# A change to a kernel

A Trainium2 kernel in Tile for eight cores. Each change is traced through the code before it is run; then its result is given, and at the end why.

## The inputs

From the reference program:

~~~python
D_MODEL = 1024
BATCH = 1
SEQ = 512
DEPTH = 2
DIFF_HEADS = 4
DIFF_DH = 64
DIFF_DV = 2 * DIFF_DH
DIFF_QK = DIFF_HEADS * 2 * DIFF_DH
DIFF_WIDTH = DIFF_HEADS * DIFF_DV
ROPE_THETA = 500000.0
ROPE_DIMS = DIFF_DH // 4
Q_BLOCK = 128
CONV_CH = D_MODEL - DIFF_WIDTH
CONV_WIDTH = 3
RET_HEADS = 4
RET_DK = D_MODEL // RET_HEADS
RET_DV = 2 * RET_DK
RET_QK = RET_HEADS * RET_DK
RET_VW = RET_HEADS * RET_DV
RET_CHUNK = 128
RET_ROPE_THETA = 10000.0
D_FF = ((8 * D_MODEL // 3 + 127) // 128) * 128
EVEN_IN = 2 * DIFF_QK + DIFF_WIDTH + 3 * CONV_CH
ODD_IN = 2 * RET_QK + 2 * RET_VW
N_EVEN = (DEPTH + 1) // 2
N_ODD = DEPTH // 2
DEEPNORM_ALPHA = (2.0 * DEPTH) ** 0.25
DEEPNORM_BETA = (8.0 * DEPTH) ** -0.25
LN_EPS = 1e-5
NEG_INF = -1e30
kernel_name = "hybrid_diffattn_shortconv_retention_macaron"
~~~

The reference program's inputs, by name, type and shape, before any split over the cores:

~~~text
x: bfloat16 [1, 512, 1024]
ln_g: bfloat16 [2, 3, 1024]
ln_b: bfloat16 [2, 3, 1024]
ffn_w_in: bfloat16 [2, 2, 1024, 5632]
ffn_w_out: bfloat16 [2, 2, 2816, 1024]
even_w_in: bfloat16 [1, 1024, 3072]
even_w_out: bfloat16 [1, 1024, 1024]
diff_lambda: bfloat16 [1, 4, 64]
diff_norm_g: bfloat16 [1, 128]
conv_w: bfloat16 [1, 3, 512]
odd_w_in: bfloat16 [1, 1024, 6144]
odd_w_out: bfloat16 [1, 2048, 1024]
ret_norm_g: bfloat16 [1, 2048]
~~~

## The kernel

This version passes the check below. Lines that stand in the diff are not repeated here, as marked.

~~~python
import math
import numpy as np
import ml_dtypes
import concourse.bass as bass
from concourse import mybir
F32 = mybir.dt.float32
I32 = mybir.dt.int32
BF = mybir.dt.bfloat16
O = mybir.AluOpType
A = mybir.ActivationFunctionType
X = mybir.AxisListType.X
G = [list(range(8))]
S = 4
FF = 352
ALPHA = 4.0 ** 0.25
EPS = 1e-5
LAMBDA_INIT = 0.8 - 0.6 * math.exp(-0.3 * 0)
SLOT = 1040
def input_shard_spec():
    return {"ffn_w_out": (None, None, ("core_a", "core_b", "hbm"), None)}
def _tables():
    bf = ml_dtypes.bfloat16
    t = {}
    t["ident"] = np.eye(128, dtype=np.float32).astype(bf)
    q = np.arange(128)
    t["tri"] = np.where(q[None, :] <= q[:, None], 0.0, -1e30).astype(bf)
    sel = (np.arange(128)[:, None] % 16 == np.arange(16)[None, :]).astype(np.float32)
    t["sel"] = np.concatenate([sel, 0.5 * sel], 1).astype(bf)
    t["ones"] = np.concatenate([np.full((128, 128), 1.0 / 1024), np.ones((128, 1))], 1).astype(bf)
    r, tt = np.arange(128) // 16, np.arange(128) % 16
    t["pair"] = ((r[:, None] // 2 == r[None, :] // 2) & (tt[:, None] == tt[None, :])).astype(np.float32).__truediv__(512).astype(bf)
    perm = np.zeros((128, 128), np.float32)
    pos = np.arange(512, dtype=np.float32)
    inv = np.exp(np.float32(-math.log(500000.0)) * np.arange(8, dtype=np.float32) * np.float32(2.0 / 16))
    ang = (pos[:, None] * inv[None, :].astype(np.float32)).astype(np.float64)
    ce, se = np.ones((128, 512)), np.zeros((128, 512))
    for b in (0, 64):
        for i in range(8):
            perm[b + 8 + i, b + i] = -1.0
            perm[b + i, b + 8 + i] = 1.0
            for o in (0, 8):
                ce[b + o + i] = np.cos(ang[:, i])
                se[b + o + i] = np.sin(ang[:, i])
    t["perm"] = perm.astype(bf)
    t["ecs"] = np.concatenate([ce, se], 1).astype(np.float32)
    inv = np.exp(np.float32(-math.log(10000.0)) * np.arange(128, dtype=np.float32) * np.float32(2.0 / 256))
    ang = (pos[None, :] * inv[:, None].astype(np.float32)).astype(np.float64)
    t["ocs"] = np.concatenate([np.cos(ang), np.sin(ang)], 1).astype(np.float32)
    d = np.arange(512)[None, :] - np.arange(128)[:, None]
    dec = []
    for h in range(4):
        lg = math.log1p(-2.0 ** (-5.0 - h))
        dec.append(np.where(d >= 0, np.exp(lg * np.maximum(d, 0)), 0.0) / 16.0)
    t["decay"] = np.concatenate(dec, 0).astype(np.float32)
    return t
def kernel(tc, ins, outs):
    nc = tc.nc
    out = outs[0]
    dram = {k: nc.inline_tensor(v, name=f"tab_{k}") for k, v in _tables().items()}
    pid = nc.sync.partition_id()
    pv = nc.vector.partition_id()
    hd = pid // 2
    half = pid % 2
    oth = nc.s_assert_within(pid + 1 - 2 * half, 0, 7)
    with tc.sbuf_pool(name="const", bufs=1) as cst, \
         tc.sbuf_pool(name="weights", bufs=1) as wp, \
         tc.sbuf_pool(name="state", bufs=1) as stp, \
         tc.sbuf_pool(name="work", bufs=2) as wk, \
# ... lines 69 to 76 stand in the diff
        xin = [ysend[s][:, 0:1024] for s in range(S)]
        win, wout = {}, {}
        def alloc_w(f):
            win[f] = wp.tile([128, 8, 2, 384], BF, name=f"win{f}", tag="win", bufs=3)
            wout[f] = wp.tile([128, 3, 1024], BF, name=f"wout{f}", tag="wout", bufs=3)
            nc.gpsimd.memset(win[f][:, :, :, FF:384], 0.0)
        for f in range(3):
            alloc_w(f)
        def load_win(f, cs):
# ... lines 86 to 159 stand in the diff
        xo = [stp.tile([128, 8, 16], BF, name=f"xo{s}") for s in range(S)]
        for s in range(S):
            nc.gpsimd.memset(ysend[s][:, 1024:SLOT], 0.0)
        neglam = cst.tile([128, 1], F32, name="neglam")
        gvs = cst.tile([128, 1], F32, name="gvs")
        cwf = cst.tile([128, 3], F32, name="cwf")
        ngf = cst.tile([128, 2], F32, name="ngf")
        lng = cst.tile([128, 2, 6, 8], F32, name="lng")
        lab = cst.tile([128, 6, 8], F32, name="lab")
        def prep_ln():
            tp = psA([128, 96], "lnT", BF)
            for i in range(2):
                nc.tensor.transpose(tp[:, i * 48:(i + 1) * 48], lnraw[:, i, :], ident[0:48, 0:48])
            nc.vector.tensor_copy(lng[:].rearrange("p i k c -> p (i k c)"), tp[:])
            nc.vector.tensor_scalar(lab[:], lng[:, 1], ALPHA, None, O.mult)
        def prep_even():
            lp = cst.tile([1, 2, 64], F32, name="lp")
            ls = cst.tile([1, 2], F32, name="ls")
            l1 = cst.tile([1, 1], F32, name="l1")
            on1 = cst.tile([1, 128], F32, name="on1")
            nc.vector.memset(on1[:], 1.0)
            lv = lamr[:].rearrange("o (a b) f -> o a b f", b=2)
            nc.vector.tensor_tensor(lp[:], lv[:, :, 0, :], lv[:, :, 1, :], O.mult)
            nc.vector.reduce_sum(ls[:], lp[:], axis=X)
            nc.scalar.activation(ls[:], ls[:], A.Exp)
            nc.vector.tensor_tensor(l1[:], ls[:, 1:2], ls[:, 0:1], O.subtract)
            nc.vector.tensor_scalar(l1[:], l1[:], -LAMBDA_INIT, None, O.add)
            lb = psA([128, 1], "lamb")
            nc.tensor.matmul(lb[:], on1[:], l1[:], start=True, stop=True)
            nc.vector.tensor_copy(neglam[:], lb[:])
            nc.vector.tensor_scalar(gvs[0:64, :], gv[0:64, :], 1.0 - LAMBDA_INIT, None, O.mult)
            nc.vector.tensor_copy(cwf[64:128, :], cw[64:128, :])
            nc.vector.tensor_scalar(wE[:, :, 0:128], wE[:, :, 0:128], 0.125, None, O.mult)
        def prep_odd():
            nc.vector.tensor_copy(ngf[:], ng[:])
            sm = cst.tile([128, 2, 8], F32, name="wvsum")
            mean = cst.tile([128, 8], F32, name="wvmean")
            nc.vector.reduce_sum(sm[:, 0, :], wO[:, :, 768:1024], axis=X)
            nc.vector.reduce_sum(sm[:, 1, :], wOv[:], axis=X)
            nc.vector.tensor_tensor(mean[:], sm[:, 0, :], sm[:, 1, :], O.add)
            nc.vector.tensor_scalar(mean[:], mean[:], -1.0 / 512, None, O.mult)
            for c in range(8):
                nc.scalar.activation(wO[:, c, 768:1024], wO[:, c, 768:1024], A.Identity, bias=mean[:, c:c + 1])
        def rsqrt(v, shape, tag):
            y = wk.tile(shape, F32, name=f"rs_y{tag}")
            t = wk.tile(shape, F32, name=f"rs_t{tag}")
            nc.vector.tensor_scalar(y[:].bitcast(I32), v.bitcast(I32), -0.5, float(0x5F1FFFF9), O.mult, O.add)
            for k, c in ((0.703952253, 0.703952253 * 2.38924456), (0.5, 1.5)):
                nc.vector.tensor_tensor(t[:], y[:], v, O.mult)
                nc.vector.scalar_tensor_tensor(t[:], t[:], -k, y[:], O.mult, O.mult)
                nc.vector.scalar_tensor_tensor(y[:], t[:], c, y[:], O.add, O.mult)
            return y
        def packed(s):
            xc = wk.tile([128, 8, 128], BF, name="xc", bufs=1)
# ... lines 214 to 222 stand in the diff
                    [(c, i, m) for i in range(2) for m in range(3) for c in range(8)]
            for c, i, m in order:
                first = c == 0 and (m == 0 or not c_outer)
# ... lines 226 to 237 stand in the diff
        def exchange(k, s, scale_half, odd=False, last=False):
            w = SLOT if odd else 1024
            with tc.collective(replica_groups=G, shared_outs=[slots[s][:]], sems=1, stream=f"a{s}") as cc:
# ... lines 241 to 246 stand in the diff
                for b in range(2):
                    mm(zp[:, 192:193], pair[:], slots[s][:, 1024 + b:1025 + b], b == 0, b == 1)
# ... lines 249 to 265 stand in the diff
            v = wk.tile([128, 16], F32, name="var")
            nc.scalar.activation(msq[:], zp[:, 128:144], A.Square)
            nc.vector.tensor_tensor(v[:], zp[:, 144:160], msq[:], O.subtract)
            nc.vector.tensor_scalar(v[:], v[:], 0.0, EPS, O.max, O.add)
            rstd = rsqrt(v[:], [128, 16], "16")
            bc = [128, 8, 16]
            t1 = wk.tile(bc, F32, name="t1")
            nc.vector.tensor_tensor(t1[:], z[:], zp[:, 128:144].unsqueeze(1).to_broadcast(bc), O.subtract)
            nc.vector.tensor_tensor(t1[:], t1[:], lng[:, 0, k, :].unsqueeze(2).to_broadcast(bc), O.mult)
            t2 = wk.tile(bc, F32, name="t2")
            nc.vector.tensor_tensor(t2[:], t1[:], rstd[:].unsqueeze(1).to_broadcast(bc), O.mult)
            nc.vector.tensor_tensor(xo[s][:], t2[:], lng[:, 1, k, :].unsqueeze(2).to_broadcast(bc), O.add)
            if not last:
                with tc.collective(replica_groups=G, shared_outs=[xT[s][:]], sems=1, stream=f"g{s}") as cc:
                    inc = cc.remote_dma_broadcast_einops(xT[s][:].rearrange("p r c t -> p r (c t)"),
# ... lines 281 to 288 stand in the diff
                rows = wk.tile([16, 1024], BF, name="rows", bufs=1)
                nc.scalar.copy(rows[:, 0:512], tp[:, 0:512])
                nc.vector.tensor_copy(rows[:, 512:1024], tp[:, 512:1024])
                fin = slots[s]
                with tc.collective(replica_groups=G, shared_outs=[fin[:]], sems=1, stream=f"g{s}") as cc:
                    inc = cc.remote_dma_broadcast_einops(fin[:, 0:1024], rows[:], remote_sem=cc.sems[0], repeat="R t f -> S (R t) f")
                    cc.wait_inc(cc.sems[0], inc, acquire=[fin[:]])
                nc.sync.dma_start(out=out[0, s * 128:(s + 1) * 128, :], in_=fin[:, 0:1024])
        kE = stp.tile([128, 512], BF, name="kE")
        vE = stp.tile([128, S, 128], BF, name="vE")
        uE = stp.tile([128, 514], F32, name="uE")
        nc.gpsimd.memset(uE[64:128, 0:2], 0.0)
# ... lines 301 to 314 stand in the diff
            nc.scalar.copy(vE[:, s, :], vp[:, 0, :])
            bc = [128, 2, 128]
            r1 = wk.tile(bc, F32, name="r1")
# ... lines 318 to 340 stand in the diff
                mm(sc[:, 0:nk], qr[rows, :], kE[rows, 0:nk], True, False)
                mm(sc[:, t0:nk], ident[:], tri[:], False, True)
# ... lines 343 to 370 stand in the diff
            evac_y(y, s)
        kO = stp.tile([128, 2, 512], BF, name="kO")
        vO = stp.tile([128, S, 256], BF, name="vO")
# ... lines 374 to 380 stand in the diff
            gp = psA([128, 512], "gv")
# ... lines 382 to 388 stand in the diff
            cb = ocs[:, t0:nk].unsqueeze(1).to_broadcast(bc)
            sb = ocs[:, 512 + t0:512 + nk].unsqueeze(1).to_broadcast(bc)
            r1 = wk.tile(bc, F32, name="q1", bufs=1)
# ... lines 392 to 412 stand in the diff
                    d = s - kb
# ... lines 414 to 422 stand in the diff
            nc.vector.tensor_copy(ysend[s][:, 1024:1025], ssp[:])
            nc.vector.tensor_tensor(ysend[s][:, 1025:1026], ssp[:], ysend[s][:, 1024:1025], O.subtract)
            y = ps.tile([128, 1024], F32, name="y", tag="Y", bufs=1)
            for n in range(2):
# ... lines 427 to 433 stand in the diff
            for hf, eng in ((0, nc.scalar.copy), (1, nc.vector.tensor_copy)):
# ... lines 435 to 462 stand in the diff
~~~

## The check

Each version is built for the chip and then run in the instruction-level simulator with its race detector on. The run must end, and the outputs must be finite and agree with the reference within bounds. A version can fail by a data race, a semaphore race, a deadlock, NaN or inf, wrong values, a read of memory that it has not written, or a refusal by the build. The simulator fills memory that was never written with NaN and refuses most reads of bytes that still belong to an earlier tile. Tile gives a tile its slot at its first write; tiles of one tag take their slots in the order in which the code first writes them, while other ready work may be reordered; a deadlock over slots is found when the kernel is built.

## Change 1, to the kernel above

~~~diff
--- before.py
+++ after.py
@@ -69,8 +69,9 @@
          tc.psum_pool(name="ps", bufs=1) as ps:
         def psA(shape, name, dt=F32):
             return ps.tile(shape, dt, name=name, tag="A", bufs=4)
+        last_mm = [None]
         def mm(o, l, r, start, stop):
-            nc.tensor.matmul(o, l, r, start=start, stop=stop)
+            last_mm[0] = nc.tensor.matmul(o, l, r, start=start, stop=stop)
         ident = cst.tile([128, 128], BF, name="ident")
         nc.sync.dma_start(out=ident[:], in_=dram["ident"][:])
         ysend = [stp.tile([128, SLOT], BF, name=f"ysend{s}") for s in range(S)]
@@ -86,74 +87,94 @@
             l, j = divmod(f, 2)
             for u in range(2):
                 src = ins["ffn_w_in"][l, j, cs.start * 128:cs.stop * 128, bass.ds(pid * FF + u * 2816, FF)]
-                nc.sync.dma_start(out=win[f][:, cs, u, 0:FF], in_=src.rearrange("(c p) f -> p c f", p=128))
+                dma(win[f][:, cs, u, 0:FF], src.rearrange("(c p) f -> p c f", p=128))
         def load_wout(f):
             l, j = divmod(f, 2)
             src = ins["ffn_w_out"][l, j]
-            nc.sync.dma_start(out=wout[f][:, 0:2, :], in_=src[0:256, :].rearrange("(m p) f -> p m f", p=128))
-            nc.sync.dma_start(out=wout[f][0:96, 2, :], in_=src[256:352, :])
-        nc.sync.dma_start(out=xin[0], in_=ins["x"][0, 0:128, :])
-        load_win(0, slice(0, 2))
-        nc.sync.dma_start(out=xin[1], in_=ins["x"][0, 128:256, :])
-        load_win(0, slice(2, 4))
-        nc.sync.dma_start(out=xin[2], in_=ins["x"][0, 256:384, :])
-        load_win(0, slice(4, 6))
-        nc.sync.dma_start(out=xin[3], in_=ins["x"][0, 384:512, :])
-        load_win(0, slice(6, 8))
-        load_wout(0)
-        def const(name, shape, dt):
-            t = cst.tile(shape, dt, name=f"c_{name}")
-            nc.sync.dma_start(out=t[:], in_=dram[name][:])
-            return t
-        sel = const("sel", [128, 32], BF)
-        ones = const("ones", [128, 129], BF)
+            dma(wout[f][:, 0:2, :], src[0:256, :].rearrange("(m p) f -> p m f", p=128))
+            dma(wout[f][0:96, 2, :], src[256:352, :])
+        pace = [None]
+        def dma(o, i):
+            d = nc.sync.dma_start(out=o, in_=i)
+            if pace[0] is not None:
+                tc.add_manual_dep(d.ins, pace[0].ins.name,
+                                  mybir.DependencyInfo(mybir.DependencyClass.Sync, mybir.DependencyReason.DATA),
+                                  reason="spread the loads")
+        def load_x(s):
+            dma(xin[s], ins["x"][0, s * 128:(s + 1) * 128, :])
+        const_t = {}
+        for name, shape, dt in (("sel", [128, 32], BF), ("ones", [128, 129], BF), ("ecs", [128, 1024], F32),
+                                ("perm", [128, 128], BF), ("tri", [128, 128], BF), ("ocs", [128, 1024], F32),
+                                ("pair", [128, 128], BF)):
+            const_t[name] = cst.tile(shape, dt, name=f"c_{name}")
+        sel, ones, ecs, perm, tri, ocs, pair = (const_t[n] for n in ("sel", "ones", "ecs", "perm", "tri", "ocs", "pair"))
+        def const(name):
+            dma(const_t[name][:], dram[name][:])
         lnraw = cst.tile([48, 2, 128], BF, name="lnraw")
-        nc.sync.dma_start(out=lnraw[:, 0, :], in_=ins["ln_g"].rearrange("d l (c p) -> (d l c) p", p=128))
-        nc.sync.dma_start(out=lnraw[:, 1, :], in_=ins["ln_b"].rearrange("d l (c p) -> (d l c) p", p=128))
+        def load_ln():
+            dma(lnraw[:, 0, :], ins["ln_g"].rearrange("d l (c p) -> (d l c) p", p=128))
+            dma(lnraw[:, 1, :], ins["ln_b"].rearrange("d l (c p) -> (d l c) p", p=128))
         wE = wp.tile([128, 8, 640], BF, name="wE")
         nc.gpsimd.memset(wE[:, :, 384:448], 0.0)
         ew = ins["even_w_in"][0].rearrange("(c p) f -> p c f", p=128)
-        nc.sync.dma_start(out=wE[:, :, 0:128], in_=ew[:, :, bass.ds(hd * 128, 128)])
-        nc.sync.dma_start(out=wE[:, :, 128:256], in_=ew[:, :, bass.ds(hd * 128 + 512, 128)])
-        nc.sync.dma_start(out=wE[:, :, 256:320], in_=ew[:, :, bass.ds(pid * 64 + 2560, 64)])
-        nc.sync.dma_start(out=wE[:, :, 320:384], in_=ew[:, :, bass.ds(pid * 64 + 2048, 64)])
-        nc.sync.dma_start(out=wE[:, :, 448:512], in_=ew[:, :, bass.ds(pid * 64 + 1536, 64)])
-        nc.sync.dma_start(out=wE[:, :, 512:576], in_=ew[:, :, bass.ds(pid * 64 + 1024, 64)])
-        nc.sync.dma_start(out=wE[:, :, 576:640], in_=ew[:, :, bass.ds(oth * 64 + 1024, 64)])
         wEo = wp.tile([128, 1024], BF, name="wEo")
-        nc.sync.dma_start(out=wEo[0:64, :], in_=ins["even_w_out"][0, bass.ds(pid * 64, 64), :])
-        nc.sync.dma_start(out=wEo[64:128, :], in_=ins["even_w_out"][0, bass.ds(pid * 64 + 512, 64), :])
-        ecs = const("ecs", [128, 1024], F32)
-        perm = const("perm", [128, 128], BF)
-        tri = const("tri", [128, 128], BF)
         cw = cst.tile([128, 3], BF, name="cw")
         gv = cst.tile([128, 1], BF, name="gv")
         lamr = cst.tile([1, 4, 64], BF, name="lamr")
-        with nc.allow_non_contiguous_dma(reason="small per-channel vectors"):
-            nc.sync.dma_start(out=cw[64:128, :], in_=ins["conv_w"][0, :, bass.ds(pid * 64, 64)].rearrange("k p -> p k"))
-            nc.sync.dma_start(out=gv[0:64, :], in_=ins["diff_norm_g"][:, bass.ds(half * 64, 64)].rearrange("o p -> p o"))
-        nc.sync.dma_start(out=lamr[:], in_=ins["diff_lambda"][:])
-        load_win(1, slice(0, 8))
-        load_wout(1)
-        load_win(2, slice(0, 8))
-        load_wout(2)
+        def load_even_small():
+            with nc.allow_non_contiguous_dma(reason="small per-channel vectors"):
+                dma(cw[64:128, :], ins["conv_w"][0, :, bass.ds(pid * 64, 64)].rearrange("k p -> p k"))
+                dma(gv[0:64, :], ins["diff_norm_g"][:, bass.ds(half * 64, 64)].rearrange("o p -> p o"))
+            dma(lamr[:], ins["diff_lambda"][:])
         wO = wp.tile([128, 8, 1024], BF, name="wO")
         wOv = wp.tile([128, 8, 256], BF, name="wOv")
         wOo = wp.tile([128, 2, 1024], BF, name="wOo")
         ow = ins["odd_w_in"][0].rearrange("(c p) f -> p c f", p=128)
-        nc.sync.dma_start(out=wO[:, :, 768:1024], in_=ow[:, :, bass.ds(pid * 256 + 2048, 256)])
-        nc.sync.dma_start(out=wOv[:], in_=ow[:, :, bass.ds(oth * 256 + 2048, 256)])
-        nc.sync.dma_start(out=wO[:, :, 0:256], in_=ow[:, :, bass.ds(hd * 256, 256)])
-        nc.sync.dma_start(out=wO[:, :, 256:512], in_=ow[:, :, bass.ds(hd * 256 + 1024, 256)])
-        nc.sync.dma_start(out=wO[:, :, 512:768], in_=ow[:, :, bass.ds(pid * 256 + 4096, 256)])
-        nc.sync.dma_start(out=wOo[:], in_=ins["odd_w_out"][0, bass.ds(pid * 256, 256), :].rearrange("(j p) f -> p j f", p=128))
-        ocs = const("ocs", [128, 1024], F32)
-        pair = const("pair", [128, 128], BF)
         decay = cst.tile([128, 512], F32, name="decay")
-        nc.sync.dma_start(out=decay[:], in_=dram["decay"][bass.ds(hd * 128, 128), :])
         ng = cst.tile([128, 2], BF, name="ng")
-        with nc.allow_non_contiguous_dma(reason="small per-channel vectors"):
-            nc.sync.dma_start(out=ng[:], in_=ins["ret_norm_g"][:, bass.ds(pid * 256, 256)].rearrange("o (j p) -> p (o j)", p=128))
+        def load_odd_small():
+            dma(decay[:], dram["decay"][bass.ds(hd * 128, 128), :])
+            with nc.allow_non_contiguous_dma(reason="small per-channel vectors"):
+                dma(ng[:], ins["ret_norm_g"][:, bass.ds(pid * 256, 256)].rearrange("o (j p) -> p (o j)", p=128))
+        load_x(0)
+        for c in range(0, 8, 2):
+            load_win(0, slice(c, c + 2))
+        load_x(1)
+        const("sel"), const("ones"), load_ln()
+        load_wout(0)
+        load_x(2)
+        load_x(3)
+        MB = 1.0 / (1 << 20)
+        queue = []
+        sent = [0]
+        def later(nbytes, f, *args):
+            queue.append((nbytes, lambda: f(*args)))
+        for o, src in ((0, hd * 128), (128, hd * 128 + 512), (256, pid * 64 + 2560), (320, pid * 64 + 2048),
+                       (448, pid * 64 + 1536), (512, pid * 64 + 1024), (576, oth * 64 + 1024)):
+            w = 128 if o < 256 else 64
+            later(2 * 1024 * w * 2, dma, wE[:, :, o:o + w], ew[:, :, bass.ds(src, w)])
+        later(1 << 17, const, "perm"), later(1 << 15, const, "tri")
+        later(1 << 16, load_even_small)
+        later(1 << 18, lambda: dma(ecs[:, 0:512], dram["ecs"][:, 0:512]))
+        later(1 << 18, lambda: dma(ecs[:, 512:1024], dram["ecs"][:, 512:1024]))
+        later(1 << 17, lambda: dma(wEo[0:64, :], ins["even_w_out"][0, bass.ds(pid * 64, 64), :]))
+        later(1 << 17, lambda: dma(wEo[64:128, :], ins["even_w_out"][0, bass.ds(pid * 64 + 512, 64), :]))
+        def later_ffn(f):
+            for c in range(0, 8, 2):
+                later(360448, load_win, f, slice(c, c + 2))
+            later(720896, load_wout, f)
+        later_ffn(1)
+        for h in (slice(0, 4), slice(4, 8)):
+            later(1 << 18, dma, wO[:, h, 768:1024], ow[:, h, bass.ds(pid * 256 + 2048, 256)])
+            later(1 << 18, dma, wOv[:, h, :], ow[:, h, bass.ds(oth * 256 + 2048, 256)])
+        later_ffn(2)
+        for o, src in ((0, hd * 256), (256, hd * 256 + 1024), (512, pid * 256 + 4096)):
+            for h in (slice(0, 4), slice(4, 8)):
+                later(1 << 18, dma, wO[:, h, o:o + 256], ow[:, h, bass.ds(src, 256)])
+        later(1 << 18, const, "ocs"), later(1 << 15, const, "pair")
+        later(1 << 18, load_odd_small)
+        later(1 << 19, lambda: dma(wOo[:], ins["odd_w_out"][0, bass.ds(pid * 256, 256), :].rearrange("(j p) f -> p j f", p=128)))
+        later_ffn(3)
         xT = [stp.tile([128, 8, 8, 16], BF, name=f"xT{s}") for s in range(S)]
         xa = [stp.tile([128, 8, 16], F32, name=f"xa{s}") for s in range(S)]
         slots = [stp.tile([128, SLOT], BF, name=f"slots{s}") for s in range(S)]
@@ -214,9 +235,11 @@
             nc.vector.tensor_copy(xc[:].rearrange("p c (r t) -> p c r t", r=8), xT[s][:].rearrange("p r c t -> p c r t"))
             return xc
         def evac_y(y, s):
-            nc.scalar.copy(ysend[s][:, 0:512], y[:, 0:512])
-            nc.vector.tensor_copy(ysend[s][:, 512:1024], y[:, 512:1024])
+            for n in range(2):
+                nc.scalar.copy(ysend[s][:, n * 512:(n + 1) * 512], y[:, n * 512:(n + 1) * 512])
+        done = {}
         def ffn(f, s, c_outer=False):
+            yield lat[s], 3200, 700, None
             g = psA([128, 3, 128], "gate")
             u = psA([128, 3, 128], "up")
             order = [(c, i, m) for c in range(8) for i in range(2) for m in range(3)] if c_outer else \
@@ -226,12 +249,14 @@
                 final = c == 7 and (m == 2 or not c_outer)
                 mm((g, u)[i][:, m, :], win[f][:, c, i, m * 128:(m + 1) * 128], xT[s][:, :, c, :], first, final)
             sg = wk.tile([128, 3, 128], F32, name="sg")
-            hT = wk.tile([128, 3, 128], BF, name="hT")
+            hT = wk.tile([128, 3, 128], BF, name=f"hT{s}", tag=f"m1{s}", bufs=1)
             nc.scalar.activation(sg[:], g[:], A.Silu)
-            nc.vector.tensor_tensor(hT[:], u[:], sg[:], O.mult)
+            for m in range(3):
+                nc.vector.tensor_tensor(hT[:, m, :], u[:, m, :], sg[:, m, :], O.mult)
+            yield 500, 1600, 0, None
             y = ps.tile([128, 1024], F32, name="y", tag="Y", bufs=1)
-            for n in range(2):
-                for m in range(3):
+            for m in range(3):
+                for n in range(2):
                     k = 128 if m < 2 else 96
                     mm(y[:, n * 512:(n + 1) * 512], hT[0:k, m, :], wout[f][0:k, m, n * 512:(n + 1) * 512], m == 0, m == 2)
             evac_y(y, s)
@@ -241,6 +266,7 @@
                 inc = cc.remote_dma_broadcast_einops(slots[s][:, 0:w], ysend[s][:, 0:w], remote_sem=cc.sems[0],
                                                      rearrange="R (S t) f -> S (R t) f")
                 cc.wait_inc(cc.sems[0], inc, acquire=[slots[s][:]])
+            yield 3500, 150, 2300 if odd else 450, None
             zp = ps.tile([128, 512], F32, name="zp", tag="Z", bufs=2)
             sl = sel[:, 16:32] if scale_half else sel[:, 0:16]
             if odd:
@@ -249,17 +275,19 @@
                 v = wk.tile([128, 1], F32, name="rv")
                 nc.vector.tensor_scalar(v[:], zp[:, 192:193], EPS, None, O.add)
                 rs = rsqrt(v[:], [128, 1], "1")
-                sels = wk.tile([128, 16], BF, name="sels")
+                sels = wk.tile([128, 16], BF, name=f"sels{s}", tag=f"sels{s}", bufs=1)
                 nc.vector.tensor_scalar(sels[:], sl, rs[:], None, O.mult)
                 sl = sels[:]
+                yield 2300, 150, 450, None
             for c in range(8):
                 mm(zp[:, c * 16:(c + 1) * 16], slots[s][:, c * 128:(c + 1) * 128], sl, True, True)
             zv = zp[:, 0:128].rearrange("p (c t) -> p c t", c=8)
-            zz = wk.tile([128, 8, 2, 16], BF, name="zz")
-            z = wk.tile([128, 8, 16], F32, name="z")
+            zz = wk.tile([128, 8, 2, 16], BF, name=f"zz{s}", tag=f"zz{s}", bufs=1)
+            z = wk.tile([128, 8, 16], F32, name=f"z{s}", tag=f"z{s}", bufs=1)
             nc.vector.tensor_tensor(zz[:, :, 0, :], zv, xa[s][:], O.add)
+            nc.scalar.activation(zz[:, :, 1, :], zz[:, :, 0, :], A.Square)
             nc.vector.tensor_tensor(z[:], zv, xa[s][:], O.add)
-            nc.scalar.activation(zz[:, :, 1, :], zz[:, :, 0, :], A.Square)
+            yield 1000, 280, 2800, None
             for c in range(8):
                 mm(zp[:, 128:160], ones[:, 0:128], zz[:, c, :, :].rearrange("p a t -> p (a t)"), c == 0, c == 7)
             msq = wk.tile([128, 16], F32, name="msq")
@@ -281,8 +309,10 @@
                                                          xo[s][:].rearrange("p c t -> p (c t)"),
                                                          remote_sem=cc.sems[0], repeat="R p f -> S p R f")
                     cc.wait_inc(cc.sems[0], inc, acquire=[xT[s][:]])
+                lat[s] = 6500
                 nc.vector.scalar_tensor_tensor(xa[s][:], t2[:], ALPHA, lab[:, k, :].unsqueeze(2).to_broadcast(bc), O.mult, O.add)
             else:
+                yield 3500, 150, 600, None
                 tp = psA([16, 1024], "outT", BF)
                 for c in range(8):
                     nc.tensor.transpose(tp[:, c * 128:(c + 1) * 128], xo[s][:, c, :], ident[:])
@@ -301,14 +331,16 @@
         def even(s):
             t0 = s * 128
             nk = t0 + 128
+            yield lat[s], 3000, 2000, ("A", s)
+            done["A", s + 1] = True
             pr = psA([128, 4, 128], "qkc")
+            xc = packed(s)
             for m in range(4):
                 for c in range(8):
                     mm(pr[:, m, :], wE[:, c, m * 128:(m + 1) * 128], xT[s][:, :, c, :], c == 0, c == 7)
             qkb = wk.tile([128, 2, 128], BF, name="qkb")
             nc.scalar.copy(qkb[:], pr[:, 0:2, :])
             vp = psA([128, 3, 128], "vp")
-            xc = packed(s)
             for c in range(8):
                 mm(vp[:, 0, :], xc[:, c, :], wE[:, c, 512:640], c == 0, c == 7)
             mm(vp[:, 1:3, :], perm[:], qkb[:], True, True)
@@ -318,23 +350,26 @@
             r2 = wk.tile(bc, F32, name="r2")
             nc.vector.tensor_tensor(r1[:], pr[:, 0:2, :], ecs[:, t0:nk].unsqueeze(1).to_broadcast(bc), O.mult)
             nc.vector.tensor_tensor(r2[:], vp[:, 1:3, :], ecs[:, 512 + t0:512 + nk].unsqueeze(1).to_broadcast(bc), O.mult)
-            qr = wk.tile([128, 128], BF, name="qr")
+            qr = wk.tile([128, 128], BF, name=f"qr{s}", tag=f"m4{s}", bufs=1)
             nc.vector.tensor_tensor(qr[:], r1[:, 0, :], r2[:, 0, :], O.add)
             nc.vector.tensor_tensor(kE[:, t0:nk], r1[:, 1, :], r2[:, 1, :], O.add)
-            cat = wk.tile([128, 128], BF, name="cat")
+            cat = wk.tile([128, 128], BF, name=f"cat{s}", tag=f"m3{s}", bufs=1)
             cx = wk.tile([128, 128], F32, name="cx")
             hi = slice(64, 128)
             nc.scalar.copy(cx[hi, :], pr[0:64, 2, :])
             nc.vector.tensor_tensor(uE[hi, 2 + t0:2 + nk], pr[hi, 2, :], cx[hi, :], O.mult)
             cy = wk.tile([128, 128], F32, name="cy")
-            nc.vector.tensor_scalar(cy[hi, :], uE[hi, t0:nk], cwf[hi, 0:1], None, O.mult)
-            nc.vector.scalar_tensor_tensor(cy[hi, :], uE[hi, t0 + 1:nk + 1], cwf[hi, 1:2], cy[hi, :], O.mult, O.add)
-            nc.vector.scalar_tensor_tensor(cy[hi, :], uE[hi, t0 + 2:nk + 2], cwf[hi, 2:3], cy[hi, :], O.mult, O.add)
+            ct = wk.tile([128, 128], F32, name="ct")
+            nc.gpsimd.tensor_scalar(cy[hi, :], uE[hi, t0:nk], cwf[hi, 0:1], None, O.mult)
+            for i in (1, 2):
+                nc.gpsimd.tensor_scalar(ct[hi, :], uE[hi, t0 + i:nk + i], cwf[hi, i:i + 1], None, O.mult)
+                nc.gpsimd.tensor_tensor(cy[hi, :], cy[hi, :], ct[hi, :], O.add)
             nc.vector.tensor_tensor(cat[hi, :], pr[hi, 3, :], cy[hi, :], O.mult)
-            mx = wk.tile([128, 2], F32, name="mx")
-            ssum = wk.tile([128, 2], F32, name="ssum")
-            rec = wk.tile([128, 2], F32, name="rec")
-            pb = wk.tile([128, 2, 512], BF, name="pb")
+            yield 1900, 700, 1700, None
+            mx = wk.tile([128, 2], F32, name=f"mx{s}", tag=f"mx{s}", bufs=1)
+            ssum = wk.tile([128, 2], F32, name=f"ssum{s}", tag=f"ssum{s}", bufs=1)
+            rec = wk.tile([128, 2], F32, name=f"rec{s}", tag=f"rec{s}", bufs=1)
+            pb = wk.tile([128, 2, 512], BF, name=f"pb{s}", tag=f"pb{s}", bufs=1)
             for b in range(2):
                 rows = slice(b * 64, b * 64 + 64)
                 sc = psA([128, 512], "sc")
@@ -343,28 +378,32 @@
                 nc.vector.reduce_max(mx[:, b:b + 1], sc[:, 0:nk], axis=X, negate=True)
                 nc.scalar.activation(pb[:, b, 0:nk], sc[:, 0:nk], A.Exp, bias=mx[:, b:b + 1], accum_out=ssum[:, b:b + 1])
             nc.vector.reciprocal(rec[:], ssum[:])
-            dg = wk.tile([128, 2, 128], BF, name="dg")
+            dg = wk.tile([128, 2, 128], BF, name=f"dg{s}", tag=f"m2{s}", bufs=1)
             nc.vector.tensor_scalar(dg[:, 0, :], ident[:], rec[:, 0:1], None, O.mult)
             nc.vector.tensor_scalar(dg[:, 1, :], ident[:], rec[:, 1:2], neglam[:], O.mult, O.mult)
+            yield 3000, 300 + 100 * s, 0, None
             at = psA([128, 512], "at")
             for kb in range(s + 1):
                 for b in range(2):
                     mm(at[:, kb * 128:(kb + 1) * 128], pb[:, b, kb * 128:(kb + 1) * 128], dg[:, b, :], b == 0, b == 1)
-            ats = wk.tile([128, 512], BF, name="ats")
+            ats = wk.tile([128, 512], BF, name=f"ats{s}", tag=f"m1{s}", bufs=1)
             nc.scalar.copy(ats[:, 0:nk], at[:, 0:nk])
+            yield 800, 70 * (s + 1), 1500, None
             av = psA([128, 128], "av")
             for kb in range(s + 1):
                 mm(av[:], ats[:, kb * 128:(kb + 1) * 128], vE[:, kb, :], kb == 0, kb == s)
             sq = wk.tile([128, 128], BF, name="sq")
-            ss = wk.tile([128, 1], F32, name="ss")
+            ss = wk.tile([128, 1], F32, name=f"ss{s}", tag=f"ss{s}", bufs=1)
             nc.scalar.activation(sq[:], av[:], A.Square, accum_out=ss[:])
             nc.vector.tensor_scalar(ss[:], ss[:], 1.0 / 128, EPS, O.mult, O.add)
             rs = rsqrt(ss[:], [128, 1], "1")
-            an = wk.tile([128, 64], BF, name="an")
+            an = wk.tile([128, 64], BF, name=f"an{s}", tag=f"an{s}", bufs=1)
             nc.vector.tensor_scalar(an[:], av[:, 0:64], rs[:], None, O.mult)
+            yield 2800, 70, 150, None
             tp = psA([64, 128], "anT", BF)
             nc.tensor.transpose(tp[:], an[:], ident[:])
             nc.vector.tensor_scalar(cat[0:64, :], tp[:], gvs[0:64, :], None, O.mult)
+            yield 450, 530, 0, None
             y = ps.tile([128, 1024], F32, name="y", tag="Y", bufs=1)
             for n in range(2):
                 mm(y[:, n * 512:(n + 1) * 512], cat[:], wEo[:, n * 512:(n + 1) * 512], True, True)
@@ -374,7 +413,10 @@
         def odd(s):
             t0 = s * 128
             nk = t0 + 128
+            yield lat[s], 4300, 2200, ("B", s)
+            done["B", s + 1] = True
             pr = psA([128, 4, 128], "qk")
+            xc = packed(s)
             for m in range(4):
                 for c in range(8):
                     mm(pr[:, m, :], wO[:, c, m * 128:(m + 1) * 128], xT[s][:, :, c, :], c == 0, c == 7)
@@ -382,7 +424,6 @@
             for m in range(2):
                 for c in range(8):
                     mm(gp[:, m * 128:(m + 1) * 128], wO[:, c, 512 + m * 128:512 + (m + 1) * 128], xT[s][:, :, c, :], c == 0, c == 7)
-            xc = packed(s)
             for c in range(8):
                 mm(gp[:, 256:512], xc[:, c, :], wO[:, c, 768:1024], c == 0, c == 7)
             bc = [128, 4, 128]
@@ -392,21 +433,23 @@
             r2 = wk.tile(bc, F32, name="q2", bufs=1)
             nc.vector.tensor_tensor(r1[:], pr[:], cb, O.mult)
             nc.vector.tensor_tensor(r2[:], pr[:], sb, O.mult)
-            qr = wk.tile([128, 2, 128], BF, name="qro")
-            nc.vector.tensor_tensor(qr[:, 0, :], r1[:, 0, :], r2[:, 1, :], O.subtract)
-            nc.vector.tensor_tensor(qr[:, 1, :], r1[:, 1, :], r2[:, 0, :], O.add)
-            nc.vector.tensor_tensor(kO[:, 0, t0:nk], r1[:, 2, :], r2[:, 3, :], O.subtract)
-            nc.vector.tensor_tensor(kO[:, 1, t0:nk], r1[:, 3, :], r2[:, 2, :], O.add)
+            qr = wk.tile([128, 2, 128], BF, name=f"qro{s}", tag=f"m3{s}", bufs=1)
+            nc.gpsimd.tensor_tensor(qr[:, 0, :], r1[:, 0, :], r2[:, 1, :], O.subtract)
+            nc.gpsimd.tensor_tensor(qr[:, 1, :], r1[:, 1, :], r2[:, 0, :], O.add)
+            nc.gpsimd.tensor_tensor(kO[:, 0, t0:nk], r1[:, 2, :], r2[:, 3, :], O.subtract)
+            nc.gpsimd.tensor_tensor(kO[:, 1, t0:nk], r1[:, 3, :], r2[:, 2, :], O.add)
             nc.scalar.copy(vO[:, s, :], gp[:, 256:512])
-            sg = wk.tile([128, 2, 128], F32, name="sgo")
+            sg = wk.tile([128, 2, 128], F32, name=f"sgo{s}", tag=f"m1{s}", bufs=1)
             nc.scalar.activation(sg[:], gp[:, 0:256].rearrange("p (j t) -> p j t", j=2), A.Silu)
+            yield 900, 140 * (s + 1), 600, None
             sc = psA([128, 512], "sco")
             for kb in range(s + 1):
                 d = s - kb
                 for j in range(2):
                     mm(sc[:, d * 128:(d + 1) * 128], kO[:, j, kb * 128:(kb + 1) * 128], qr[:, j, :], j == 0, j == 1)
-            scb = wk.tile([128, 512], BF, name="scb")
+            scb = wk.tile([128, 512], BF, name=f"scb{s}", tag=f"pb{s}", bufs=1)
             nc.vector.tensor_tensor(scb[:, 0:nk], sc[:, 0:nk], decay[:, 0:nk], O.mult)
+            yield 800, 140 * (s + 1), 500, None
             yv = psA([128, 2, 128], "yv")
             for j in range(2):
                 for kb in range(s + 1):
@@ -414,9 +457,10 @@
                     mm(yv[:, j, :], vO[:, kb, j * 128:(j + 1) * 128], scb[:, d * 128:(d + 1) * 128], kb == 0, kb == s)
             sq = wk.tile([128, 2, 128], BF, name="sqo")
             nc.scalar.activation(sq[:], yv[:], A.Square)
-            zT = wk.tile([128, 2, 128], BF, name="zT")
+            zT = wk.tile([128, 2, 128], BF, name=f"zT{s}", tag=f"m2{s}", bufs=1)
             for j in range(2):
                 nc.vector.scalar_tensor_tensor(zT[:, j, :], yv[:, j, :], ngf[:, j:j + 1], sg[:, j, :], O.mult, O.mult)
+            yield 800, 1100, 200, None
             ssp = psA([128, 1], "ssp")
             for j in range(2):
                 mm(ssp[:], sq[:, j, :], ones[:, 128:129], j == 0, j == 1)
@@ -427,7 +471,10 @@
                 for j in range(2):
                     mm(y[:, n * 512:(n + 1) * 512], zT[:, j, :], wOo[:, j, n * 512:(n + 1) * 512], j == 0, j == 1)
             evac_y(y, s)
-        for s in range(S):
+        lat = [0] * S
+        def stream(s):
+            yield 0, 600, 800, ("T", s)
+            done["T", s + 1] = True
             tp = psA([128, 8, 128], "xTp", BF)
             for c in range(8):
                 nc.tensor.transpose(tp[:, c, :], xin[s][:, c * 128:(c + 1) * 128], ident[:])
@@ -435,28 +482,53 @@
                 cs = slice(hf * 4, hf * 4 + 4)
                 eng(xT[s][:, :, cs, :].rearrange("p r c t -> p c r t"), tp[:, cs, :].rearrange("p c (r t) -> p c r t", r=8))
             nc.vector.tensor_scalar(xa[s][:], xT[s][:, bass.ds(pv, 1), :, :].rearrange("p r c t -> p (r c) t"), ALPHA, None, O.mult)
-        for s in range(S):
-            ffn(0, s, c_outer=s < 2)
+            lat[s] = 1200
+            yield from ffn(0, s, c_outer=s < 2)
             if s == 0:
                 prep_ln()
-            exchange(0, s, True)
-        alloc_w(3)
-        load_win(3, slice(0, 8))
-        load_wout(3)
-        prep_even()
-        for s in range(S):
-            even(s)
-            exchange(1, s, False)
-        for s in range(S):
-            ffn(1, s)
-            exchange(2, s, True)
-        prep_odd()
-        for s in range(S):
-            ffn(2, s)
-            exchange(3, s, True)
-        for s in range(S):
-            odd(s)
-            exchange(4, s, False, odd=True)
-        for s in range(S):
-            ffn(3, s)
-            exchange(5, s, True, last=True)
+            yield from exchange(0, s, True)
+            if s == 0:
+                prep_even()
+            yield from even(s)
+            yield from exchange(1, s, False)
+            yield from ffn(1, s)
+            yield from exchange(2, s, True)
+            yield from ffn(2, s)
+            if s == 1:
+                prep_odd()
+            yield from exchange(3, s, True)
+            yield from odd(s)
+            yield from exchange(4, s, False, odd=True)
+            yield from ffn(3, s)
+            yield from exchange(5, s, True, last=True)
+        for p in ("T", "A", "B"):
+            done[p, 0] = True
+        E = mybir.EngineType
+        with tc.manual_schedule(engines={E.PE, E.Activation, E.DVE, E.Pool, E.SP}):
+            gens = [stream(s) for s in range(S)]
+            nxt, ready = {}, {}
+            for s, g in enumerate(gens):
+                l, p, d, need = next(g)
+                nxt[s], ready[s] = (p, d, need), l
+            t = dve = 0.0
+            credit = 0.0
+            while nxt:
+                s = min((s for s in nxt if nxt[s][2] is None or nxt[s][2] in done), key=lambda s: (max(ready[s], t), ready[s], s))
+                p, d, _ = nxt[s]
+                t = max(t, ready[s]) + p
+                pace[0] = last_mm[0]
+                try:
+                    l, p2, d2, need = next(gens[s])
+                    dve = max(dve, t) + d
+                    nxt[s], ready[s] = (p2, d2, need), max(t + l, dve + 300)
+                except StopIteration:
+                    del nxt[s]
+                credit = t * 1e-3 * 0.2 / MB
+                while queue and credit > sent[0]:
+                    n, f = queue[0]
+                    if 3 not in win and len(queue) <= 5:
+                        alloc_w(3)
+                    queue.pop(0)
+                    sent[0] += n
+                    f()
+            assert not queue
~~~

### Trace

1. Hunks, in order.
 - `mm` stores its instruction in `last_mm`.
 - Loads go through `dma`, which adds a Sync dependency on `pace[0]`. Most loads enter `queue`, and the const tiles are allocated first.
 - `evac_y` becomes two ScalarE copies.
 - `ffn` becomes a generator, with hT under tag `m1{s}` and the y loop m-outer.
 - `exchange` gains yields while `zp` (tag Z, `bufs=2`) stays allocated; sels, zz and z become per-stream.
 - `even` and `odd` gain yields, per-stream tags and GpSimd arithmetic.
 - The driver interleaves four `stream(s)` generators by a model of t and dve, under `tc.manual_schedule` for PE, ACT, DVE, Pool and SP. It drains `queue` by credit and calls `alloc_w(3)` there.

2. Operands. The new GpSimd operations read uE, cwf, cy, ct, r1 and r2, all SBUF; the Trainium skill's PSUM page bars GpSimd only from PSUM. `uE` itself is still written by VectorE from `pr`. The y loop alternates two banks, one accumulation group in each, so no `start` clears another open group. These close.

3. Are weights queued before their readers are emitted? Credit is 0.2 MiB per 1000 units of t. wE totals 2.25 MiB and the small even vectors start at 2.41 MiB. The model must be run: pick the lowest (max(ready,t), ready, s); t = max(ready,t)+p; dve = max(dve,t)+d; ready = max(t+l, dve+300).
 - The T segments go s0 to s3: t=2400, dve=3800, ready 1800, 2500, 3300, 4100.
 - First ffn(0) segments: t=5600, 8800, 12000, 15200. Second: 16800, 18400, 20000, 21600.
 - At t=15200 the credit is 3.04 MiB, so the small even loads are out. `prep_even` is emitted at t=23030. Closed.

4. Is `alloc_w(3)` safe? The bytes ahead of ffn(3) are 10.875 MiB, so it fires after t=54375, while the last read of `win[0]` was emitted by 15200 and of `wout[0]` by 21600. Queue length is 5 when `load_win(3)` heads it, so `win[3]` exists before its use. Closed. The pace dependency always names an already emitted matmul, so it points backward.

5. Which tiles live across a yield without a per-stream tag? `zp` in `exchange` and `sqo` in `odd`. `zp` is first written after `yield 3500, 150, 2300 if odd else 450, None`, and then used again after `yield 1000, 280, 2800, None` by `mm(zp[:, 128:160], ones[:, 0:128], ...)`. Nothing in the driver's `need` guards Z. Can three streams be between those points at once?

6. exchange(0). Start s0 t=21750, start s1 22050, finish s0 23030, finish s1 23330, start s2 23650, start s3 25250, finish s2 29660, finish s3 35940. At most two live. State: s0 ready 29530, s1 29830, s2 36160, s3 42440.

7. even and exchange(1).
 - First even segments end at 32660 (s0), 35660 (s1), 39640 (s2) and 45440 (s3), with s0's and s1's second segments ending at 36640 and 40340.
 - Then 45740 (s0), 46440 (s2), 46840 (s1), 48230 (s0), 48930 (s3), 50000 (s1), 50500 (s2), 51430 (s0), 53660 (s3), 54630 (s1), 54840 (s2). Final segments: 55370 (s0), 56180 (s1), 58820 (s2), 59870 (s3), with s3's two preceding ones at 55650 and 58890 and s2's at 57710.
 - zp: start s0 59040, start s1 60020, finish s0 60320 (ready 66820), finish s1 61300 (ready 67800), start s2 62470, start s3 63520. dve=66970; s2 ready 66820, s3 ready 67270. Two live again, no third.

8. ffn(1).
 - s0 and s2 tie at 66820 and s0 wins: t=70020, dve=70720, ready 71020.
 - s2 finishes its zp: 70300, dve=73520, ready 76800. s3 finishes: 70580, dve=76320, ready 77080.
 - s1 first ffn segment: 73780, dve=77020, ready 77320.
 - s0 second: 75380, ready 78880 (exchange(2)).
 - s2 first: 80000, ready 81000. s3 first: 83200, dve=83900, ready 84200.
 - s1 second: 84800, ready 88300.

9. exchange(2).
 - s0 (78880) starts zp: t=84950, dve=85400, ready 85950.
 - s2 (81000) second ffn: 86550, ready 90050. s3 (84200) second ffn: 88150, ready 91650.
 - s0 (85950) finishes zp: 88430, dve=91230, ready 94930. None live.
 - s1 (88300) starts zp: t=88580, dve=91230+450=91680, ready max(89580, 91980)=91980. One live.
 - s2 (90050) starts zp: t=90200, dve=92130, ready 92430. Two live.
 - Candidates now: s0 94930, s1 91980, s2 92430, s3 91650. The minimum is s3, whose pending segment is the first zp segment. It allocates a third `zp` while s1 and s2 both still owe their `ones` matmuls.
 The margin is 330 units of fixed integers, so this does not depend on run time.

10. What does the third zp do? s3's first write, `mm(zp[:, c * 16:(c + 1) * 16], slots[s]...)`, needs the slot of s1's or of s2's zp. That is released only after s1's `mm(zp[:, 128:160]...)` and the `msq`, `v` and `t1` reads. Those are emitted later, and PE belongs to the manual order, so s1's matmul stands behind s3's blocked matmul on the same engine. The Trainium skill's TensorE page has MATMULs in program order, with only LDWEIGHTS pulled ahead, so the engine cannot step past it. The slot cycle closes: s3's write waits for s1's release, and s1's release waits behind s3's write.

11. Remaining places, briefly. `sqo` also crosses a yield with two buffers, but it lies beyond the cycle. `prep_odd` runs only in stream 1 while `odd(0)` is gated only by ("B", 0); that order also lies later and is not needed. The per-stream tags `m1{s}` to `m4{s}` and `pb{s}` are reused serially within a stream, each earlier tile's last read emitted before the next tile's write. kE and kO reads are gated by the "A" and "B" keys set when the preceding stream's first segment is emitted. These raise nothing earlier.

12. Weighing. The early loads, `alloc_w(3)` and the new engine assignments close. The third simultaneous `zp` in exchange(2) is fixed by the emission order and cannot be avoided by timing. The forecast is a slot deadlock over tag Z, found while the kernel is built, before any value can be computed.

Verdict before the run: it deadlocks (chance of passing: 4 in 100).

### Result

The version deadlocked.

~~~text
concourse.bass_interp.DeadlockException: Deadlock detected!
Tile zp_1860 (needed by I-1861, InstMatmult from kernel.py::74) is waiting for a slot of tag 'Z' of pool 'ps' (bufs=2); all of that tag's slots are held by zp_1832, zp_1846.
If the tiles on a line above must be live at the same time, raise bufs= for their tag or give some of them another tag.
Core 0, ins I-1862, InstMatmult from kernel.py::74 deadlocked waiting for instruction I-1861, InstMatmult from kernel.py::74 to start in instruction I-1862
Core 0, ins I-1863, InstMatmult from kernel.py::74 deadlocked waiting for instruction I-1861, InstMatmult from kernel.py::74 to start in instruction I-1863
Core 0, ins I-1865, InstMatmult from kernel.py::74 deadlocked waiting for instruction I-1862, InstMatmult from concourse/kernels/
~~~

## Trying a fix

Steps 9 and 10 found it: zp_1832 and zp_1846 are the tiles of s1 and s2, zp_1860 that of s3, and I-1861 is its blocked matmul on tag 'Z'. A repair must leave no shared-slot tile live across a yield; `sqo` in `odd` has the same slip.

~~~diff
--- before.py
+++ after.py
@@ -280,4 +280,5 @@
                 sl = sels[:]
                 yield 2300, 150, 450, None
+                zp = ps.tile([128, 512], F32, name="zp", tag="Z", bufs=2)
             for c in range(8):
                 mm(zp[:, c * 16:(c + 1) * 16], slots[s][:, c * 128:(c + 1) * 128], sl, True, True)
@@ -289,4 +290,5 @@
             nc.vector.tensor_tensor(z[:], zv, xa[s][:], O.add)
             yield 1000, 280, 2800, None
+            zp = ps.tile([128, 512], F32, name="zp", tag="Z", bufs=2)
             for c in range(8):
                 mm(zp[:, 128:160], ones[:, 0:128], zz[:, c, :, :].rearrange("p a t -> p (a t)"), c == 0, c == 7)
@@ -456,5 +458,5 @@
                     d = s - kb
                     mm(yv[:, j, :], vO[:, kb, j * 128:(j + 1) * 128], scb[:, d * 128:(d + 1) * 128], kb == 0, kb == s)
-            sq = wk.tile([128, 2, 128], BF, name="sqo")
+            sq = wk.tile([128, 2, 128], BF, name=f"sqo{s}", tag=f"m3{s}", bufs=1)
             nc.scalar.activation(sq[:], yv[:], A.Square)
             zT = wk.tile([128, 2, 128], BF, name=f"zT{s}", tag=f"m2{s}", bufs=1)
~~~

Each zp now has its last read before the next yield, so every Z slot wait points backward in emission order. PSUM stays at eight banks. The tile `sqo` takes the slot of `qro`, equal in size and last read by the score matmuls, so SBUF does not grow. Continuing the model puts `prep_odd` at t=111560, before odd(0), and all loads before their readers. A hidden race or a build limit remains the risk. Chance of passing: 85 in 100.

The patched version passed the check.

The run confirms that the slot cycle is gone; the patched version was not run on a chip. It cures the fault and keeps the interleaving; a fresh `zp` may wait for an earlier segment's reads. "A repair must leave no shared-slot tile live across a yield" is too strong: a limit in the driver on streams holding Z would also do. No run shows that `sqo` was a fault, nor tests its hunk alone.

## Why change 1 failed

A slot of a tag is freed after the last use of the tile in it, and the message states how many tag 'Z' has. Under `tc.manual_schedule` the engine order is the order of emission. The first write of s3's `zp` is a matmul, and the `ones` matmuls of s1 and s2, which must run before either slot is freed, are emitted after it on the same engine. That closes the cycle. In the first kernel `exchange` ran whole for each stream, so in the code's order the last use of one `zp` came before the first write of the next.

On a chip. The build stops while the instructions are being ordered, so no program exists and nothing reaches a chip.

The trace in hindsight. The forecast was right. Steps 5, 9 and 10 decided it. Recounted through the T, ffn, exchange and even segments, the times agree, as do the queue's charges of 2.25 MiB for wE (the factor `2 * 1024 * w * 2` is twice the bytes that its loads move) and 10.875 MiB ahead of ffn(3). Step 11 left `sqo` open, and the runs do not settle it: the first stopped earlier, and the patched version gives it a per-stream slot. The order of `prep_odd` against `odd` is the same in the patched version, which the check accepted.

To carry over. When straight-line code becomes generators interleaved under a manual schedule, list every tile that lives across a yield, run the driver's choices, and compare how many streams can hold that tag at once with its bufs.
